# A change to a kernel

A Trainium2 kernel in raw Bass. Each change is traced through the code before it is run; then its result is given, and at the end why.

## The inputs

From the reference program:

~~~python
D_MODEL = 1024
BATCH = 1
SEQ = 512
DEPTH = 1
DEC_BATCH = 8
DEC_SEQ = 8
PAST_LEN = 1024
PAGE_SIZE = 128
N_META = 16
HEAD_DIM = 64
N_HEADS = D_MODEL // 128
N_KV = N_HEADS // 4
Q_PER_KV = N_HEADS // N_KV
WINDOW = 128
ATT_BLOCK = 128
GLA_HEADS = 4
GLA_DK = D_MODEL // 2
GLA_DV = D_MODEL
GLA_HK = GLA_DK // GLA_HEADS
GLA_HV = GLA_DV // GLA_HEADS
GLA_RANK = 16
GLA_TAU = 16.0
GLA_CHUNK = 64
N_GROUPS = 4
EXP_PER_GROUP = 8
N_EXPERTS = N_GROUPS * EXP_PER_GROUP
TOP_K = 2
D_EXPERT = D_MODEL // 4
DN_ALPHA = (2.0 * DEPTH) ** 0.25
DN_BETA = (8.0 * DEPTH) ** -0.25
EPS = 1e-5
IN_WIDTHS = (N_HEADS * HEAD_DIM, N_KV * HEAD_DIM, N_KV * HEAD_DIM, GLA_DK, GLA_DK, GLA_DV, GLA_RANK, GLA_DV, 2 * D_MODEL)
kernel_name = "hybrid_swa_gla_hmoe_decoder_step"
~~~

The reference program's inputs, by name, type and shape:

~~~text
x_prompt: float32 [1, 512, 1024]
x_sample: float32 [8, 8, 1024]
state_swa_k: float32 [1, 8, 128, 2, 64]
state_swa_v: float32 [1, 8, 128, 2, 64]
state_gla: float32 [1, 8, 4, 128, 256]
meta_tokens: float32 [16, 1024]
ln_emb_g: float32 [1024]
ln_emb_b: float32 [1024]
w_in: float32 [1, 1024, 5904]
b_gate: float32 [1, 2048]
attn_sink: float32 [1, 8]
w_alpha2: float32 [1, 16, 512]
b_alpha: float32 [1, 512]
gla_norm_g: float32 [1, 1024]
w_attn_br: float32 [1, 512, 1024]
w_gla_br: float32 [1, 1024, 1024]
w_out: float32 [1, 1024, 1024]
ln1_g: float32 [1, 1024]
ln1_b: float32 [1, 1024]
w_router_group: float32 [1, 1024, 4]
b_router_group: float32 [1, 4]
w_router_expert: float32 [1, 1024, 32]
b_router_expert: float32 [1, 32]
w_exp_gate: float32 [1, 32, 1024, 256]
w_exp_up: float32 [1, 32, 1024, 256]
w_exp_down: float32 [1, 32, 256, 1024]
ln2_g: float32 [1, 1024]
ln2_b: float32 [1, 1024]
~~~

## The kernel

This version passes the check below. Parts that the changes do not touch are left out, as marked.

~~~python
import concourse.bass as bass
from concourse import mybir
from contextlib import ExitStack
P = 128
D = 1024
KC = D // P
SEQ, NB_S, T_S, N_META = 512, 8, 8, 16
NS = NB_S * T_S
TQ = SEQ + NS
T = TQ + N_META
TILES = 5
ROWS = [P, P, P, P, NS]
ROWS_ALL = [P, P, P, P, NS + N_META]
HQ = TQ // 2
HA = T // 2
HEADS, N_KV, HD, WINDOW = 8, 2, 64, 128
GH, HK, HV = 4, 128, 256
CH = 64
NCH = SEQ // CH
RANK = 16
N_EXP, N_GRP, EPG, F = 32, 4, 8, 256
EPS = 1e-5
ALPHA = 2.0 ** 0.25
C_Q, C_K, C_V, C_GQ, C_GK, C_GV, C_GA, C_GR, C_GATE = 0, 512, 640, 768, 1280, 1792, 2816, 2832, 3856
MAX_PAIRS = 33
# ... lines 26 to 43 stand in the diff
VEC = {}
_at = 0
# ... lines 46 to 54 left out
def job_order():
# ... lines 56 to 84 left out
    for g in range(GH):
# ... lines 86 to 94 left out
        o += [(("sU", g, x), "V") for x in SU_ORDER]
    o += [(("gr", t, x), "A") for t in (3, 7) for x in range(2)]
    o += [(("yT", i, x), "V") for i in range(TILES) for x in range(2)]
# ... lines 98 to 106 stand in the diff
            o.append((("mix", 1, i), "V"))
        if i:
            o += [(("h1T", i - 1, 0), "A"), (("h1T", i - 1, 1), "V" if i == TILES else "A")]
    o.append((("rt", TILES - 1), "V"))
# ... lines 111 to 118 left out
def layout():
    at = {}
# ... lines 121 to 124 left out
        at[n] = top
        top += -(-w * 4 // 32) * 32
    at["end"] = top
    def inside(base, items):
        x = at[base]
        for n, w in items:
            at[n] = x
            x += -(-w * 4 // 32) * 32
        return x
# ... lines 134 to 151 left out
    at["wgu2"] = mid + 2 * GU + 2 * DN
    at["wd2"] = at["wgu2"] + GU
    assert at["wd2"] + DN <= at["yaT"]
    at["wgu3"], at["wd3"], at["wd4"] = at["ring"], at["ring"] + GU, at["ring"] + GU + DN
# ... lines 156 to 169 stand in the diff
    ALU, ACT, AX = mybir.AluOpType, mybir.ActivationFunctionType, mybir.AxisListType
# ... lines 171 to 174 left out
    for eng in "AV":
# ... lines 176 to 182 left out
    with ctx:
# ... lines 184 to 186 left out
        def sb(name, shape, dt=f32):
            n = 1
            for x in shape[1:]:
                n *= x
            views.append(name)
            ap = nc.alloc_sbuf_tensor_at(f"{name}_{len(views)}", [P, n], dt, offset=arena_base + AT[name])[:, :]
            if len(shape) == 3:
                ap = ap.rearrange("p (a b) -> p a b", b=shape[2])
            if len(shape) == 4:
                ap = ap.rearrange("p (a b c) -> p a b c", b=shape[2], c=shape[3])
            return ap
        def rounded(name, shape):
            return sb(name, shape, f32r)
        def sem(name):
            return ctx.enter_context(nc.semaphore(name))
        const = sb("const", [P, CONST_W])
        vec = sb("vec", [P, VEC_W])
        def cst(n):
            return const[:, CONST[n][0]:CONST[n][0] + CONST[n][1]]
# ... lines 206 to 208 left out
        bias = cst("bias").rearrange("p (h k c) -> p h k c", h=4, k=2)
        sbias = cst("sbias").rearrange("p (k c) -> p k c", k=2)
        lng, lnb = sb("lng", [P, D]), sb("lnb", [P, D])
        wrt = sb("wrt", [P, KC, 36])
        small = sb("small", [P, 256])
        ring = sb("ring", [P, RING + 2, SLOT])
        hx = sb("osb", [P, KC, T])
        ring_r = rounded("ring", [P, RING + 2, SLOT])
        hT_hi, hT_lo = rounded("hT", [P, KC, T]), rounded("osb", [P, KC, T])
        lo_r, lo_ln = rounded("hlo_r", [P, 5, T]), rounded("hlo_ln", [P, 3, T])
        gq, gk = sb("gq", [P, GH, TQ]), sb("gk", [P, GH, T])
        gq_flat = sb("gq", [P, GH * TQ])
        sg = sb("gq", [P, 8, TQ])
        gv = sb("gv", [P, TILES, D])
        yg_hi, yg_lo = rounded("gv", [P, 8, TQ]), rounded("gq", [P, 8, TQ])
        h, osb, mixT = sb("gv", [P, TILES, D]), sb("osb", [P, TILES, D]), sb("osb", [P, 8, TQ])
# ... lines 225 to 232 left out
        S, PT = sb("S", [P, 3, 512]), sb("PT", [P, 3, 4 * P])
        sbk, sbv, kbT = sb("sbk", [P, 8, P]), sb("sbv", [P, 8, P]), sb("kbT", [P, 8, P])
        stat = sb("stat", [P, 3, 16])
        kem, am = sb("kem", [P, 2, 5, P]), sb("am", [P, 2, 4 * P + NS])
        Sp, s0, kes = sb("Sp", [P, 9, 256]), sb("s0", [P, 8, 256]), sb("kes", [P, 8, P])
# ... lines 238 to 243 stand in the diff
        mv = small[:, 204:214].rearrange("p (i c) -> p i c", c=2)
        rstd = small[:, 214:224]
        epsc = small[:, 224:226]
        wgu = [[sb(f"wgu{2 * n + a}", [P, 2, KC, F]) for a in range(2)] for n in range(NSLOT)]
        wd = [[sb(f"wd{2 * n + a}", [P, 2, D]) for a in range(2)] for n in range(NSLOT)]
        Xg, XT, Yt = sb("Xg", [P, NX, D]), sb("XT", [P, KC, P]), sb("Yt", [P, NY, D])
        sil, act_, aT = sb("sil", [P, F]), sb("act", [P, F]), sb("aT", [P, 2, P])
        rowhot, onepair = sb("rowhot", [P, 10, P]), sb("onepair", [P, 10, 3, COLS])
# ... lines 252 to 258 stand in the diff
        wsel = ctx.enter_context(nc.sbuf_tensor("wsel", [P, 1], f32))
        rs_off = [0]
        rs_base = sb("rs", [P, 4 * TQ])
# ... lines 262 to 266 left out
        R = {}
# ... lines 268 to 273 left out
        psum = [ctx.enter_context(nc.psum_tensor(f"bank{n}", [P, 512], f32)) for n in range(NBANK)]
        last_bank = psum[NBANK - 1]
        def bank(key):
            return psum[INDEX[key] % NBANK]
        h_d = nc.dram_tensor("h_spill", [TILES * P, D], f32, kind="Internal").ap()
        h1_d = nc.dram_tensor("h1_rows", [TQ, D], f32, kind="Internal").ap()
        y_d = nc.dram_tensor("first_rows", [TQ, D], f32, kind="Internal").ap()
# ... lines 281 to 287 left out
        ln_in = sem("ln_in")
        wchunk = [sem(f"wchunk{n}") for n in range(RING)]
        psum_full = sem("psum_full")
        act_drained = sem("act_drained")
        dve_drained = sem("dve_drained")
# ... lines 293 to 307 left out
        yg_split = sem("yg_split")
# ... lines 309 to 314 stand in the diff
        dec_ready = sem("dec_ready")
        exp_ready = sem("exp_ready")
        qk_ready = sem("qk_ready")
# ... lines 318 to 323 stand in the diff
        s0_in = sem("s0_in")
# ... lines 325 to 333 left out
        h1_stored = sem("h1_stored")
# ... lines 335 to 347 left out
        gathered = [sem(f"gathered{n}") for n in range(NX)]
        y_sent = [sem(f"y_sent{n}") for n in range(NY)]
        idx_ready = sem("idx_ready")
        x_scaled, dn_half = sem("x_scaled"), sem("dn_half")
# ... lines 352 to 354 left out
        w_ready = sem("w_ready")
# ... lines 356 to 362 stand in the diff
        block = ctx.enter_context(nc.Block())
        def wait_job(eng, key):
            eng.wait_ge(act_drained if DRAINER[key] == "A" else dve_drained, DRAINS[key])
        def wait_inputs(eng):
            for i in range(TILES):
                eng.wait_ge(x_in[i], 32 if i == TILES - 1 else 16)
        def wait_full(eng, key):
            eng.wait_ge(psum_full, INDEX[key] + 1)
        def chunk_parts(n):
            slot = ring[:, PLACE[CHUNKS.index(n) % RING], :]
            w_in = A["w_in"][0].rearrange("(k p) n -> p k n", p=P)
            place = slot.rearrange("p (k n) -> p k n", n=256)
# ... lines 375 to 378 left out
            if n == "ga":
                place = slot[:, 0:KC * RANK].rearrange("p (k n) -> p k n", n=RANK)
                return place, [(place, w_in[:, :, C_GA:C_GA + RANK])]
            cols = {"kv": C_K, "gq": C_GQ, "gk": C_GK, "gv": C_GV, "gatesA": C_GATE, "gatesB": C_GATE + D}
# ... lines 383 to 394 left out
        def flat(n):
            w = KC * RANK if n == "ga" else 4 * 256 if n[:3] == "brA" else SLOT
            c, high = PLACE[CHUNKS.index(n) % RING], PLACE[RING + CHUNKS.index(n) % 2]
            return ring[:, c, 0:w], ring_r[:, c, 0:w], ring_r[:, high, 0:w]
        def parts(n):
            w = RANK if n == "ga" else 256
            _, low, high = flat(n)
# ... lines 402 to 420 stand in the diff
            eng.wait_ge(wchunk[c % RING], 16 * total)
        @block.sync
        def _(sp):
            def wo_half_in(x):
                w = A["w_out"][0].rearrange("(k p) n -> p k n", p=P)[:, :, 512 * x:512 * x + 512]
                for i in range(2):
                    sp.dma_start(wo_places[x][i].rearrange("p (k n) -> p k n", n=512), w[:, 4 * i:4 * i + 4, :])\
                      .then_inc(wo_in[x], 16)
            sp.dma_start(const[:, 0:384], A["const"][:, 0:384]).then_inc(const_in, 16)
            sp.dma_start(vec, A["vec"]).then_inc(const_in, 16)
            for c, n in enumerate(CHUNKS):
                if c == 0:
                    sp.wait_ge(x_in[2], 16)
                if c == 2:
                    wait_inputs(sp)
                if c >= RING:
                    wait_full(sp, LAST_USE[c - RING][1])
                for place, src in chunk_parts(n)[1]:
                    sp.dma_start(place, src).then_inc(wchunk[c % RING], 16)
                if n == "q1":
                    sp.dma_start(const[:, 384:CONST_W], A["const"][:, 384:CONST_W]).then_inc(tables_in, 16)
            wait_full(sp, ("gB", 7, 1))
            wo_half_in(0)
            wait_full(sp, ("bA", 7, 1))
            wo_half_in(1)
            def gate_up_in(e, n, a):
                for half, w in enumerate(("w_exp_gate", "w_exp_up")):
                    sp.dma_start(wgu[n][a][:, half], A[w][0][e, :, :].rearrange("e (p k) f -> p (e k) f", p=P))\
                      .then_inc(wg_in[n], 16)
            def down_in(e, n, a):
                sp.dma_start(wd[n][a][:, :, :], A["w_exp_down"][0][e, :, :].rearrange("e (p k) n -> p (e k) n", p=P))\
                  .then_inc(wd_in[n], 16)
            def expert(g, a):
# ... lines 454 to 471 stand in the diff
                n, k = use(g, NSLOT)
                sp.wait_ge(gu_full[n], k)
                for a in range(2):
                    gate_up_in(experts[a], n, a)
            def pair_down_in(g, experts):
                n, k = use(g, NSLOT)
                sp.wait_ge(dn_full[n], k)
# ... lines 479 to 485 left out
            sp.wait_ge(list_ready, 1)
            pairs = sp.value_load(lst[0:1, 128:129], min_val=FIXED + 1, max_val=MAX_PAIRS)
            with sp.Fori(FIXED, pairs) as g:
                both = [bass.ds(sp.value_load(lst[0:1, bass.ds(g * 2 + a, 1)], min_val=0, max_val=N_EXP - 1), 1)
# ... lines 490 to 495 stand in the diff
            pool.dma_start(w2[:, :], A["w_alpha2"][0]).then_inc(w2_in, 16)
            pool.dma_start(lng, A["ln_emb_g"].partition_broadcast(P)).then_inc(ln_in, 16)
            pool.dma_start(lnb, A["ln_emb_b"].partition_broadcast(P)).then_inc(ln_in, 16)
            for i in range(TILES):
                cols = slice(i * P, i * P + ROWS_ALL[i])
# ... lines 501 to 505 left out
            for b in range(2):
                k, vv = (("state_swa_k", 5), ("state_swa_v", 6))[b]
                s_in = A[k][0]
                pool.dma_start(O[vv][0][:, 0:WINDOW - T_S], s_in[:, T_S:WINDOW]).then_inc(out_done, 16)
                OUTS[0] += 1
            pool.dma_start(y_d[0:SEQ, :], A["x_prompt"][0]).then_inc(y_set, 16)
            pool.dma_start(y_d[SEQ:TQ, :], A["x_sample"].rearrange("b t d -> (b t) d")).then_inc(y_set, 16)
# ... lines 513 to 551 left out
            pool.dma_start(lng, A["ln2_g"][0].partition_broadcast(P)).then_inc(ln_in, 16)
            pool.dma_start(lnb, A["ln2_b"][0].partition_broadcast(P)).then_inc(ln_in, 16)
            pool.wait_ge(h1_stored, 16 * TILES)
            pool.wait_ge(y_set, 32)
            pool.wait_ge(tb_ready, 1)
            def hold(g):
                if not isinstance(g, int):
                    pool.sem_inc(pool_held, 1)
            def gather(g, rows):
                n, _ = x_place(g)
                pool.indirect_dma_start(out=Xg[:, n, :], out_offset=None, in_=h1_d[:, :],
                                        in_offset=bass.IndirectOffsetOnAxis(ap=rows, axis=0),
                                        bounds_check=TQ - 1, oob_is_err=False).then_inc(gathered[n], 16)
            def send(g, rows):
# ... lines 566 to 568 left out
                pool.indirect_dma_start(out=y_d[:, :], out_offset=bass.IndirectOffsetOnAxis(ap=rows, axis=0),
                                        in_=Yt[:, n, :], in_offset=None,
                                        bounds_check=TQ - 1, oob_is_err=False).then_inc(y_sent[n], 16)
            def previous(g, rows):
# ... lines 573 to 593 stand in the diff
            for g in range(FIXED):
                send(g, tbi[:, 1, g:g + 1])
                if g + NX <= FIXED:
# ... lines 597 to 624 stand in the diff
        @block.scalar
        def _(act):
            chain = [0]
            def link(ins):
                chain[0] += 1
                ins.then_inc(act_chain, 1)
                act.wait_ge(act_chain, chain[0])
# ... lines 632 to 644 left out
            def sums(i):
# ... lines 646 to 649 left out
                link(act.activation(gq_flat[0:r, 0:D], h[0:r, i, :], ACT.Square, bias=mv[0:r, i, 0:1],
                                    accum_out=mv[0:r, i, 1:2]))
# ... lines 652 to 665 left out
            def turned(i):
                r = ROWS_ALL[i]
                cols = slice(i * P, i * P + r)
# ... lines 669 to 746 left out
            for u in range(n + 2):
                if u < n:
# ... lines 749 to 757 left out
                    else:
                        pv = S[:, u % 3, 0:136]
# ... lines 760 to 792 left out
            for g in range(GH):
# ... lines 794 to 807 left out
                for i in range(5):
# ... lines 809 to 812 left out
                    ins = act.activation(junk[0:r, :], osb[0:r, i, g * HV:g * HV + HV], ACT.Square,
                                         accum_out=ss[0:r, 4 * i + g:4 * i + g + 1])
# ... lines 815 to 821 left out
            for i in range(TILES):
                cols = slice(i * P, i * P + ROWS[i])
                wait_job(act, ("yT", i, 1))
                act.activation(yg_hi[:, :, cols], sg[:, :, cols], ACT.Copy).then_inc(yg_high, 1)
            act.wait_ge(sp_out, 16 * GH)
            act.wait_ge(s0_out, 16 * GH)
            act.activation(ya_hi, yaT, ACT.Copy).then_inc(ya_high, 1)
            for y in range(4):
                if y:
                    high(f"gatesB{y}")
                for name, dst, o in (("gA", sgA, 0), ("gB", sgB, 8)):
                    for n in range(4):
                        m, x = 2 * y + n // 2, n % 2
                        if y:
                            wait_job(act, ("bB", m - 2, x))
                        drain((name, m, x), dst[:, n, :], bank((name, m, x))[:, 0:HQ], func=ACT.Sigmoid,
                              bias=vc("bgate")[:, o + m:o + m + 1])
# ... lines 839 to 844 stand in the diff
                    for x in range(2 if i < TILES else 0):
# ... lines 846 to 859 left out
            def drain_xt(g):
# ... lines 861 to 864 left out
                act.activation(xv, xv, ACT.Copy, scale=ALPHA / 2).then_inc(x_scaled, 1)
# ... lines 866 to 871 left out
            def drain_at(g):
                act.wait_ge(at_full, g + 1)
                act.activation(aT, psum[4][:, 0:F].rearrange("p (k c) -> p k c", k=2), ACT.Copy).then_inc(at_done, 1)
            def step(ins, g, n):
                ins.then_inc(z_step, 1)
                act.wait_ge(z_step, 5 * g - 5 + n)
            def squares(g):
# ... lines 879 to 885 stand in the diff
                step(act.activation(epsc[:, 1:2], epsc[:, 0:1], ACT.Silu), g, 5)
# ... lines 887 to 889 left out
            for g in range(FIXED):
                if g + 1 < FIXED:
                    silu(g + 1)
# ... lines 893 to 900 stand in the diff
                silu(g)
                drain_at(g)
                squares(g)
                drain_xt(g + 1)
        @block.vector
        def _(dve):
            chain = [0]
            def link(ins):
                chain[0] += 1
                ins.then_inc(dve_chain, 1)
                dve.wait_ge(dve_chain, chain[0])
            def half_statistics(buf, i, r, x):
                link(dve.bn_stats(bst[0:r, i, 6 * x:6 * x + 6], buf[0:r, i, 512 * x:512 * x + 512]))
# ... lines 914 to 946 left out
            def turned(i):
                r = ROWS_ALL[i]
                wait_full(dve, ("hT", i, 1))
                cols = slice(i * P, i * P + r)
                for k in range(4):
                    ins = dve.tensor_scalar(hx[:, 4 + k, cols], bank(("hT", i, 1))[:, k * P:k * P + r],
                                            vc("embg")[:, 4 + k:5 + k], vc("embb")[:, 4 + k:5 + k], ALU.mult, ALU.add)
# ... lines 954 to 1017 left out
                        dve.scalar_tensor_tensor(c, bank(key)[:, 0:w], HK ** -0.5 if n == "gq" else 1.0, c, ALU.mult,
                                                 ALU.mult).then_inc(dve_drained, 1)
# ... lines 1020 to 1164 left out
            for i in range(TILES):
                r = ROWS[i]
                for x in range(2):
# ... lines 1168 to 1170 left out
                    dve.tensor_tensor(sv, bank(key)[:, :].rearrange("p (k c) -> p k c", k=4)[:, :, 0:r], sv, ALU.mult)\
                       .then_inc(dve_drained, 1)
            for i in range(TILES):
                cols = slice(i * P, i * P + ROWS[i])
                dve.wait_ge(yg_high, i + 1)
# ... lines 1176 to 1181 stand in the diff
                for n in range(4):
                    key = ("bA", 2 * y + n // 2, n % 2)
                    wait_full(dve, key)
                    wait_job(dve, ("gA", 2 * y + n // 2, n % 2))
# ... lines 1186 to 1191 stand in the diff
                    wait_full(dve, key)
                    wait_job(dve, ("gB", m, x))
                    wait_job(dve, ("bA", m, x))
                    link(dve.tensor_tensor(sgB[:, n, :], bank(key)[:, 0:HQ], sgB[:, n, :], ALU.mult))
                    dve.tensor_tensor(mixT[:, m, x * HQ:x * HQ + HQ], sgA[:, n, :], sgB[:, n, :], ALU.add)\
# ... lines 1197 to 1202 stand in the diff
            link(dve.memset(R["lg"], 0.0))
            dve.wait_ge(h_back, 16 * TILES)
            dve.wait_ge(ln_in, 64)
            def logits(i):
                r = ROWS[i]
                key = ("rt", i)
# ... lines 1209 to 1226 stand in the diff
                else:
                    normalise(1, h1, i, r).then_inc(h1_normal, 1)
                    logits(3)
# ... lines 1230 to 1234 left out
                    ins.then_inc(dve_drained, 1)
                link(dve.tensor_tensor(h1[0:r, i, :], h1[0:r, i, :], lng[0:r, :], ALU.mult))
                dve.tensor_tensor(h1[0:r, i, :], h1[0:r, i, :], lnb[0:r, :], ALU.add).then_inc(h1_ready, 1)
            logits(4)
            wait_job(dve, ("rt", 4))
# ... lines 1240 to 1282 left out
            dve.tensor_scalar(R["cnt"], bank(key)[:, 0:32], 1.0, 0.5, ALU.max, ALU.subtract).then_inc(dve_drained, 1)
# ... lines 1284 to 1292 left out
            link(dve.scalar_tensor_tensor(v3("V", 32), pos, 63.5, R["nt"].rearrange("p (i e) -> p i e", i=1)
                                          .broadcast_to([P, TILES, 32]), ALU.is_gt, ALU.mult))
            dve.tensor_tensor(v3("V", 32), v3("V", 32), pos, ALU.add).then_inc(dve_drained, 1)
# ... lines 1296 to 1300 left out
            link(dve.tensor_scalar(R["pair"], R["slot"], 63.5, 1.0 / P, ALU.subtract, ALU.mult))
            link(dve.tensor_scalar(R["pair"], R["pair"], ROUND, ROUND, ALU.add, ALU.subtract))
            link(dve.scalar_tensor_tensor(R["p10"], R["pair"], -float(P), R["slot"], ALU.mult, ALU.add))
# ... lines 1304 to 1310 stand in the diff
            pair_values(0).then_inc(hot_ready, 1)
# ... lines 1312 to 1314 left out
            link(ins)
# ... lines 1316 to 1322 stand in the diff
            link(dve.tensor_reduce(R["gsum"], v3("eg", 4), AX.X, ALU.add))
# ... lines 1324 to 1330 left out
            dve.tensor_scalar(R["eg1"], R["eg1"], cst("plow"), float(N_EXP - 1), ALU.add, ALU.min).then_inc(ids_ready, 1)
# ... lines 1332 to 1335 left out
            rows, second, prompt = (R["t320"][:, a * COLS:b * COLS] for a, b in ((0, 2), (2, 3), (3, 4)))
            link(dve.tensor_copy(rows, bank(key)[:, 0:2 * COLS]))
            dve.wait_ge(tb_ready, 1)
            dve.sem_inc(dve_drained, 1)
            link(dve.scalar_tensor_tensor(second, rows[:, 0:COLS], float(PAD_ROW), rows[:, COLS:2 * COLS], ALU.add, ALU.subtract))
            dve.tensor_copy(tbi[:, 2, :], second)
            link(dve.tensor_scalar(prompt, second, float(SEQ), float(2 * PAD_ROW), ALU.is_lt, ALU.mult))
            dve.scalar_tensor_tensor(tbi[:, 3, :], second, -float(SEQ), prompt, ALU.add, ALU.add).then_inc(finish_ready, 1)
            link(dve.tensor_scalar(lst[0:1, 128:129], R["inc"][0:1, 31:32], float(FIXED + 1), None, ALU.add))
# ... lines 1345 to 1351 stand in the diff
            def drain_xt(g):
                dve.wait_ge(xt_full, g + 1)
                dve.tensor_copy(XT[:, 4:8, :], psum[1][:, :].rearrange("p (k c) -> p k c", k=4)).then_inc(xt_dve, 1)
# ... lines 1355 to 1359 left out
            def scaled(g, weight):
# ... lines 1361 to 1365 left out
                dve.scalar_tensor_tensor(yv[:, 0:512], psum[5][:, :], weight, xv[:, 0:512], ALU.mult, ALU.add)
# ... lines 1367 to 1383 stand in the diff
                dve.wait_ge(u_done, g)
                dve.scalar_tensor_tensor(Ut, Ut, z_stat[:, 6:7], lnb, ALU.mult, ALU.add).then_inc(z_ready, 1)
# ... lines 1386 to 1388 left out
            dve.wait_ge(ln_in, 96)
            for g in range(FIXED):
                if g + 1 < FIXED:
# ... lines 1392 to 1400 stand in the diff
                dve.tensor_copy(wsel[:, 0:1], tbw[:, bass.ds(g, 1)]).then_inc(w_ready, 1)
# ... lines 1402 to 1408 stand in the diff
            def open_bank(key):
# ... lines 1410 to 1416 left out
            def split_product(out, stat, mov, first, last):
                (sh, sl), (mh, ml) = stat, mov
                pe.matmul(out, sh, mh, start=first, stop=False)
                pe.matmul(out, sh, ml, start=False, stop=False)
                return pe.matmul(out, sl, mh, start=False, stop=last)
# ... lines 1422 to 1662 left out
            for y in range(4):
# ... lines 1664 to 1668 left out
                for n, (high, low), nk in (("A", (ya_hi, ya_lo), 4), ("B", (yg_hi, yg_lo), 8)):
# ... lines 1670 to 1675 left out
                    for m, x, cols in blocks:
                        bk = open_bank(("b" + n, m, x))
                        t = slice(x * HQ, x * HQ + HQ)
                        for kc in range(nk):
                            ins = split_product(bk[:, 0:HQ], (wh[:, kc, cols], wl[:, kc, cols]),
                                                (high[:, kc, t], low[:, kc, t]), kc == 0, kc == nk - 1)
                        full(ins)
            wait_job(pe, ("bB", 7, 1))
            pe.wait_ge(wrt_in, 16 * 2)
# ... lines 1685 to 1695 stand in the diff
                wait_job(pe, ("h1T", i, 1))
                bk = open_bank(("rt", i))
                r = ROWS[i]
                for kc in range(KC):
# ... lines 1700 to 1708 stand in the diff
                    mix_job(1, i)
# ... lines 1710 to 1794 left out
            pairs = pe.value_load(lst[0:1, 128:129], min_val=FIXED + 1, max_val=MAX_PAIRS)
# ... lines 1796 to 1800 left out
def constants():
    import numpy as np
    c = np.zeros((P, CONST_W), np.float32)
    def put(n, a):
        o, w = CONST[n]
        c[:, o:o + w] = np.asarray(a, np.float32).reshape(a.shape[0], -1) if a.shape[0] == P else a
# ... lines 1807 to 1814 left out
    put("scan", np.tile(scan, (P, 1)))
# ... lines 1816 to 1833 left out
    put("i4", np.tile(np.arange(4) - 99.0, (P, 1)))
    put("i8", np.tile(np.arange(8) - 99.0, (P, 1)))
    tok = p[:, None] + P * np.arange(TILES)[None, :]
    put("i4v", np.where((tok < TQ)[:, :, None], np.arange(4) - 99.0, 0.0).reshape(P, 20))
# ... lines 1838 to 1844 stand in the diff
    put("eid", np.tile(first, (P, 1)))
    put("e31", np.tile(P * 16 - 64 - first, (P, 1)))
# ... lines 1847 to 1852 left out
def kernel(**inputs):
# ... lines 1854 to 1862 left out
    def put(n, a):
        v[:, VEC[n][0]:VEC[n][0] + VEC[n][1]] = a
    sink = _np.asarray(inputs["attn_sink"])[0]
    put("sink", _np.broadcast_to(sink, (P, HEADS)))
    put("ssink", _np.tile(_np.repeat(sink.reshape(2, 4), T_S, axis=1), (1, 4)).T)
# ... lines 1868 to 1880 left out
    O = [nc.dram_tensor(f"out_{i}", shape, _mybir.dt.float32, kind="ExternalOutput").ap()
# ... lines 1882 to 1885 left out
~~~

## The check

Each version is built for the chip and then run in the instruction-level simulator with its race detector on. The run must end, and the outputs must be finite and agree with the reference within bounds. A version can fail by a data race, a semaphore race, a deadlock, NaN or inf, wrong values, a read of memory that it has not written, or a refusal by the build. The simulator fills memory that was never written with NaN and refuses most reads of bytes that still belong to an earlier tile.

## Change 1, to the kernel above

~~~diff
--- before.py
+++ after.py
@@ -26,18 +26,19 @@
 FIXED = 15
 NSLOT = 3
 COLS = MAX_PAIRS + 1
-NX, NY = 4, 1
+NX, NY, NP = 3, 1, 2
 ROUND = 12582912.0
 PAD_ROW = 4096
 NBANK = 8
 RING = 4
 SLOT = KC * 256
 PLACE = [0, 1, 2, 4, 3, 5]
+OUT_PLACE = [0, 1, 2, 3]
 CONST = {}
 _at = 0
 for _n, _w in (("ident", 128), ("tri", 128), ("ones", 128), ("scan", T), ("bias", 2048), ("sbias", 272),
                ("cmask", 64), ("smask", 64), ("bmask", 8), ("i4", 4), ("i8", 8), ("i4v", 20), ("inval", 10), ("restart", 160), ("vals", 10), ("pid", 1), ("plow", 1), ("eid", 32), ("e31", 32),
-               ("iota", 128)):
+               ("iota", COLS), ("place", 128)):
     CONST[_n] = (_at, _w)
     _at += _w
 CONST_W = _at
@@ -98,9 +99,10 @@
     for y in range(4):
         for n, eng in (("gA", "A"), ("gB", "A"), ("bA", "V"), ("bB", "V")):
             o += [((n, m, x), eng) for m in (2 * y, 2 * y + 1) for x in range(2)]
+    o.append((("mix", 0, 0), "V"))
     for i in range(TILES + 1):
-        if i < TILES:
-            o.append((("mix", 0, i), "V"))
+        if i + 1 < TILES:
+            o.append((("mix", 0, i + 1), "V"))
         if i >= 2:
             o.append((("rt", i - 2), "V"))
         if i < TILES:
@@ -156,14 +158,14 @@
     assert at["wd4"] + DN <= mid
     at["wgu4"], at["onepair"] = at["osb"], at["osb"] + GU
     assert at["onepair"] + 4 * 10 * 3 * COLS <= at["R"]
-    inside("h1", [("Xg", NX * D), ("Yt", NY * D)])
+    inside("h1", [("Xg", NX * D), ("Yt", NY * D), ("Pv1", D)])
     at["wgu5"], at["wd5"] = at["h1T"], at["h1T"] + GU
     assert at["wd5"] + DN <= top
     inside("yaT", [("sil", F), ("act", F), ("aT", F), ("Ut", D)])
     at["XT"] = at["rowhot"] = at["const"] + 4 * CONST["bias"][0]
     assert at["XT"] % 32 == 0 and at["rowhot"] + 4 * 10 * P <= at["const"] + 4 * CONST["cmask"][0]
-    at["Pv"] = at["XT"] + 4 * KC * P
-    assert at["Pv"] + 4 * D <= at["const"] + 4 * CONST["sbias"][0]
+    at["Pv0"] = at["XT"] + 4 * KC * P
+    assert at["Pv0"] + 4 * D <= at["const"] + 4 * CONST["sbias"][0]
     return at
 def decoder_kernel(nc, A, O):
     f32, i32 = mybir.dt.float32, mybir.dt.int32
@@ -238,6 +240,8 @@
         qz, junk = sb("qz", [P, 576]), sb("junk", [P, 256])
         sgA, sgB = sb("sgA", [P, 4, HQ]), sb("sgB", [P, 4, HQ])
         h1 = sb("h1", [P, TILES, D])
+        mix_hi, mix_lo = rounded("gv", [P, 8, TQ]), rounded("osb", [P, 8, TQ])
+        wo_hi = [rounded(n, [P, 2, SLOT]) for n in ("hT", "gq")]
         fin, em = small[:, 0:68].rearrange("p (g c) -> p g c", c=17), small[:, 68:104].rearrange("p (g c) -> p g c", c=9)
         ss, rr = small[:, 104:124], small[:, 124:144]
         bst = small[:, 144:144 + 60].rearrange("p (i c) -> p i c", c=12)
@@ -252,7 +256,7 @@
         tbi = ctx.enter_context(nc.sbuf_tensor("tbi", [P, 4, COLS], i32))
         tbw = ctx.enter_context(nc.sbuf_tensor("tbw", [P, COLS], f32))
         w2 = ctx.enter_context(nc.sbuf_tensor("w2", [RANK, GH * HK], f32))
-        Pv, Ut = sb("Pv", [P, D]), sb("Ut", [P, D])
+        Pv, Ut = [sb(f"Pv{n}", [P, D]) for n in range(NP)], sb("Ut", [P, D])
         z_stat = small[:, 204:212]
         lst = ctx.enter_context(nc.sbuf_tensor("lst", [1, 132], i32))
         idx = ctx.enter_context(nc.sbuf_tensor("idx", [P, 4, 2], i32))
@@ -309,6 +313,7 @@
         ya_high = sem("ya_high")
         ya_split = sem("ya_split")
         wo_in = [sem("wo_in0"), sem("wo_in1")]
+        wo_high, wo_split, mix_high, mix_split = sem("wo_high"), sem("wo_split"), sem("mix_high"), sem("mix_split")
         spilled = sem("spilled")
         h_back = sem("h_back")
         log_ready = sem("log_ready")
@@ -318,6 +323,7 @@
         state_in = sem("state_in")
         rows_moved = sem("rows_moved")
         y_set = sem("y_set")
+        all_stored = sem("all_stored")
         max_ready = sem("max_ready")
         p_exp = sem("p_exp")
         p_norm = sem("p_norm")
@@ -356,7 +362,7 @@
         y_rows = sem("y_rows")
         out_done = sem("out_done")
         finish_ready = sem("finish_ready")
-        prev_in = sem("prev_in")
+        prev_in = [sem(f"prev_in{n}") for n in range(NP)]
         z_sum, z_step, z_sq, z_ready, u_done = sem("z_sum"), sem("z_step"), sem("z_sq"), sem("z_ready"), sem("u_done")
         z_added, z_rstd, rows_out = sem("z_added"), sem("z_rstd"), sem("rows_out")
         OUTS = [0]
@@ -402,19 +408,25 @@
             return [ap.rearrange("p (k n) -> p k n", n=w) for ap in (high, low)]
         def wait_split(eng, n):
             eng.wait_ge(w_split, CHUNKS.index(n) + 1)
-        wo_places = [[ring[:, PLACE[0], :], ring[:, PLACE[1], :]], [ring[:, PLACE[2], :], ring[:, PLACE[RING], :]]]
+        wo_places = [[ring[:, OUT_PLACE[2 * x + i], :] for i in range(2)] for x in range(2)]
         def use(g, n):
             return (g % n, g // n) if isinstance(g, int) else (FIXED % n, g + (FIXED // n - FIXED))
         def x_place(g):
             return (g % NX, g // NX) if isinstance(g, int) else (FIXED % NX, g + (FIXED // NX - FIXED))
         def y_place(g):
             return (g % NY, g // NY) if isinstance(g, int) else (FIXED % NY, g + (FIXED // NY - FIXED))
+        def prev_place(g):
+            return (g % NP, (g + 1) // NP) if isinstance(g, int) else (FIXED % NP, g + ((FIXED + 1) // NP - FIXED))
+        def wait_previous(eng, g):
+            n, k = prev_place(g)
+            eng.wait_ge(prev_in[n], k * 16)
         def wait_y_free(eng, g):
             n, k = y_place(g)
             if not isinstance(g, int) or k:
                 eng.wait_ge(y_sent[n], k * 16)
-        def wo(x, kc):
-            return wo_places[x][kc // 4][:, kc % 4 * 512:kc % 4 * 512 + 512]
+        def wo_parts(x, kc):
+            at, i, c = OUT_PLACE[2 * x + kc // 4], kc // 4, slice(kc % 4 * 512, kc % 4 * 512 + 512)
+            return wo_hi[x][:, i, c], ring_r[:, at, c]
         def wait_chunk(eng, n):
             c = CHUNKS.index(n)
             total = sum(len(chunk_parts(m)[1]) for k, m in enumerate(CHUNKS[:c + 1]) if k % RING == c % RING)
@@ -454,18 +466,20 @@
                 return slice(g + 16 * a, g + 16 * a + 1)
             wait_full(sp, ("bB", 7, 1))
             sp.wait_ge(h_back, 16 * TILES)
-            for a in range(2):
-                gate_up_in(expert(0, a), 0, a)
+            gate_up_in(expert(0, 0), 0, 0)
+            wait_full(sp, ("mix", 0, TILES - 1))
+            gate_up_in(expert(0, 1), 0, 1)
+            wait_full(sp, ("mix", 1, TILES - 1))
             for a in range(2):
                 down_in(expert(0, a), 0, a)
-            gate_up_in(expert(1, 0), 1, 0)
-            down_in(expert(1, 0), 1, 0)
-            wait_full(sp, ("mix", 1, TILES - 1))
-            gate_up_in(expert(1, 1), 1, 1)
-            down_in(expert(1, 1), 1, 1)
+            for a in range(2):
+                gate_up_in(expert(1, a), 1, a)
+            for a in range(2):
+                down_in(expert(1, a), 1, a)
+            wait_full(sp, ("rt", TILES - 1))
+            sp.wait_ge(gathered[0], 16)
             gate_up_in(expert(2, 0), 2, 0)
             down_in(expert(2, 0), 2, 0)
-            wait_full(sp, ("rt", TILES - 1))
             gate_up_in(expert(2, 1), 2, 1)
             down_in(expert(2, 1), 2, 1)
             def pair_gate_up_in(g, experts):
@@ -490,6 +504,8 @@
                         for a in range(2)]
                 pair_gate_up_in(g, both)
                 pair_down_in(g, both)
+            sp.wait_ge(rows_out, pairs * 32)
+            sp.sem_inc(all_stored, 1)
         @block.gpsimd
         def _(pool):
             wait_inputs(pool)
@@ -573,21 +589,22 @@
                 n, k = y_place(g - 1) if isinstance(g, int) else (FIXED % NY, g + (FIXED // NY - FIXED - 1))
                 pool.wait_ge(y_sent[n], k * 16 + 16)
                 hold(g)
-                if not isinstance(g, int) or g > 1:
-                    pool.wait_ge(z_sq, g - 1)
+                n, k = prev_place(g)
+                pool.indirect_dma_start(out=Pv[n], out_offset=None, in_=y_d[:, :],
+                                        in_offset=bass.IndirectOffsetOnAxis(ap=rows, axis=0),
+                                        bounds_check=TQ - 1, oob_is_err=False).then_inc(prev_in[n], 16)
+            def finish(g, prompt, sample):
+                if not isinstance(g, int) or g:
+                    pool.wait_ge(z_ready, g)
                     hold(g)
-                    pool.wait_ge(u_done, g - 1)
-                    hold(g)
-                pool.indirect_dma_start(out=Pv, out_offset=None, in_=y_d[:, :],
-                                        in_offset=bass.IndirectOffsetOnAxis(ap=rows, axis=0),
-                                        bounds_check=TQ - 1, oob_is_err=False).then_inc(prev_in, 16)
-            def finish(g, prompt, sample):
-                pool.wait_ge(z_ready, g)
-                hold(g)
-                pool.indirect_dma_start(out=O[0][0], out_offset=bass.IndirectOffsetOnAxis(ap=prompt, axis=0), in_=Ut,
+                    rows = Ut
+                else:
+                    pool.wait_ge(ln_in, 96)
+                    rows = lng
+                pool.indirect_dma_start(out=O[0][0], out_offset=bass.IndirectOffsetOnAxis(ap=prompt, axis=0), in_=rows,
                                         in_offset=None, bounds_check=SEQ - 1, oob_is_err=False).then_inc(rows_out, 16)
                 pool.indirect_dma_start(out=O[1].rearrange("b t d -> (b t) d"),
-                                        out_offset=bass.IndirectOffsetOnAxis(ap=sample, axis=0), in_=Ut,
+                                        out_offset=bass.IndirectOffsetOnAxis(ap=sample, axis=0), in_=rows,
                                         in_offset=None, bounds_check=NS - 1, oob_is_err=False).then_inc(rows_out, 16)
             for g in range(NX):
                 gather(g, tbi[:, 0, g:g + 1])
@@ -597,28 +614,27 @@
                     gather(g + NX, tbi[:, 0, g + NX:g + NX + 1])
                 if g == 0:
                     pool.wait_ge(finish_ready, 1)
+                if g:
+                    finish(g - 1, tbi[:, 2, g - 1:g], tbi[:, 3, g - 1:g])
                 previous(g + 1, tbi[:, 2, g + 1:g + 2])
-                if g:
-                    finish(g, tbi[:, 2, g:g + 1], tbi[:, 3, g:g + 1])
+            finish(FIXED - 1, tbi[:, 2, FIXED - 1:FIXED], tbi[:, 3, FIXED - 1:FIXED])
             pairs = pool.value_load(lst[0:1, 128:129], min_val=FIXED + 1, max_val=MAX_PAIRS)
             with pool.Fori(FIXED, pairs) as g:
                 n, k = x_place(g)
                 pool.wait_ge(gathered[n], k * 16 + 16)
                 wait_y_free(pool, g)
                 hold(g)
-                pool.wait_ge(prev_in, g * 16)
+                wait_previous(pool, g)
                 hold(g)
-                pool.wait_ge(rows_out, g * 32 - 32)
+                pool.wait_ge(rows_out, g * 32)
                 hold(g)
                 pool.tensor_copy(idx[:, :, :], tbi[:, :, bass.ds(g, 2)]).then_inc(idx_ready, 1)
                 pool.wait_ge(idx_ready, g + (1 - FIXED))
                 hold(g)
                 send(g, idx[:, 1, 0:1])
                 gather(g + 1, idx[:, 0, 1:2])
+                finish(g, idx[:, 2, 0:1], idx[:, 3, 0:1])
                 previous(g + 1, idx[:, 2, 1:2])
-                finish(g, idx[:, 2, 0:1], idx[:, 3, 0:1])
-                pool.wait_ge(rows_out, g * 32)
-                hold(g)
             pool.wait_ge(out_done, 16 * OUTS[0])
             pool.wait_ge(sp_out, 16 * GH)
             pool.wait_ge(s0_out, 16 * GH)
@@ -839,6 +855,24 @@
                     high(f"br{name[1]}{y}")
                 if y < 3:
                     high(f"gatesA{y + 1}")
+            def out_high(x):
+                act.wait_ge(wo_in[x], 32)
+                for i in range(2):
+                    act.activation(wo_hi[x][:, i, :], wo_places[x][i], ACT.Copy).then_inc(wo_high, 1)
+            def mixed_high(i):
+                cols = slice(i * P, i * P + ROWS[i])
+                act.activation(mix_hi[:, :, cols], mixT[:, :, cols], ACT.Copy).then_inc(mix_high, 1)
+            wait_full(act, ("gB", 7, 1))
+            out_high(0)
+            wait_full(act, ("bB", 7, 0))
+            wait_job(act, ("bB", 7, 0))
+            mixed_high(0)
+            mixed_high(1)
+            wait_full(act, ("bB", 7, 1))
+            out_high(1)
+            wait_job(act, ("bB", 7, 1))
+            for i in range(2, TILES):
+                mixed_high(i)
             for i in range(TILES + 1):
                 if i:
                     r = ROWS[i - 1]
@@ -879,7 +913,7 @@
                 step(act.activation(epsc[:, 1:2], epsc[:, 0:1], ACT.Sqrt), g, 1)
                 act.wait_ge(z_sum, g)
                 for x in range(2):
-                    step(act.activation(last_bank[:, :], Pv[:, 512 * x:512 * x + 512], ACT.Square, bias=z_stat[:, 0:1],
+                    step(act.activation(last_bank[:, :], Pv[prev_place(g)[0]][:, 512 * x:512 * x + 512], ACT.Square, bias=z_stat[:, 0:1],
                                         accum_out=z_stat[:, 1 + x:2 + x]), g, 2 + x)
                 step(act.activation(z_stat[:, 4:5], z_stat[:, 1:2], ACT.Identity, scale=1.0 / D, bias=epsc[:, 0:1]), g, 4)
                 act.activation(z_stat[:, 5:6], z_stat[:, 2:3], ACT.Sqrt, scale=1.0 / D, bias=z_stat[:, 4:5]).then_inc(z_sq, 1)
@@ -893,8 +927,9 @@
                 drain_at(g)
                 if g + 2 <= FIXED:
                     drain_xt(g + 2)
-                if g:
-                    squares(g)
+                if g > 1:
+                    squares(g - 1)
+            squares(FIXED - 1)
             act.wait_ge(list_ready, 1)
             pairs = act.value_load(lst[0:1, 128:129], min_val=FIXED + 1, max_val=MAX_PAIRS)
             with act.Fori(FIXED, pairs) as g:
@@ -1176,6 +1211,11 @@
                 dve.tensor_tensor(yg_lo[:, :, cols], sg[:, :, cols], yg_hi[:, :, cols], ALU.subtract).then_inc(yg_split, 1)
             dve.wait_ge(ya_high, 1)
             dve.tensor_tensor(ya_lo, yaT, ya_hi, ALU.subtract).then_inc(ya_split, 1)
+            def out_low(x):
+                for i in range(2):
+                    dve.wait_ge(wo_high, 2 * x + i + 1)
+                    dve.tensor_tensor(ring_r[:, OUT_PLACE[2 * x + i], :], wo_places[x][i], wo_hi[x][:, i, :], ALU.subtract)\
+                       .then_inc(wo_split, 1)
             for y in range(4):
                 low(f"brA{y}")
                 low(f"brB{y}")
@@ -1186,6 +1226,8 @@
                     dve.tensor_tensor(sgA[:, n, :], bank(key)[:, 0:HQ], sgA[:, n, :], ALU.mult).then_inc(dve_drained, 1)
                 if y < 3:
                     low(f"gatesA{y + 1}")
+                else:
+                    out_low(0)
                 for n in range(4):
                     m, x = 2 * y + n // 2, n % 2
                     key = ("bB", m, x)
@@ -1197,6 +1239,15 @@
                        .then_inc(dve_drained, 1)
                 if y < 3:
                     low(f"gatesB{y + 1}")
+            def mixed_low(i):
+                cols = slice(i * P, i * P + ROWS[i])
+                dve.wait_ge(mix_high, i + 1)
+                dve.tensor_tensor(mix_lo[:, :, cols], mixT[:, :, cols], mix_hi[:, :, cols], ALU.subtract).then_inc(mix_split, 1)
+            mixed_low(0)
+            mixed_low(1)
+            out_low(1)
+            for i in range(2, TILES):
+                mixed_low(i)
             lg = R["lg"].rearrange("p (i b) -> p i b", b=36)
             wait_full(dve, ("mix", 0, 0))
             dve.tensor_copy(R["val"][:, 0:10], cst("vals"))
@@ -1209,18 +1260,23 @@
                 wait_full(dve, key)
                 dve.tensor_tensor(lg[0:r, i, :], bank(key)[0:r, 0:36], vc("brout")[0:r, :], ALU.add)\
                    .then_inc(dve_drained, 1)
+            def half_row(x, i):
+                r = ROWS[i]
+                key = ("mix", x, i)
+                wait_full(dve, key)
+                hv = h1[0:r, i, 512 * x:512 * x + 512]
+                dve.scalar_tensor_tensor(hv, hv, ALPHA, bank(key)[0:r, :], ALU.mult, ALU.add)\
+                   .then_inc(dve_drained, 1)
+                wait_job(dve, key)
+                half_statistics(h1, i, r, x)
+            half_row(0, 0)
             for i in range(TILES):
                 r = ROWS[i]
-                for x in range(2):
-                    key = ("mix", x, i)
-                    wait_full(dve, key)
-                    hv = h1[0:r, i, 512 * x:512 * x + 512]
-                    dve.scalar_tensor_tensor(hv, hv, ALPHA, bank(key)[0:r, :], ALU.mult, ALU.add)\
-                       .then_inc(dve_drained, 1)
-                    if x == 0 and i >= 2:
-                        logits(i - 2)
-                    wait_job(dve, key)
-                    half_statistics(h1, i, r, x)
+                if i + 1 < TILES:
+                    half_row(0, i + 1)
+                if i >= 2:
+                    logits(i - 2)
+                half_row(1, i)
                 statistics(i, r)
                 if i < TILES - 1:
                     link(normalise(1, h1, i, r))
@@ -1304,7 +1360,7 @@
             def ten(ap, n):
                 return ap.rearrange("p (c n) -> p c n", n=1).broadcast_to([P, ap.shape[1], n])
             hot = R["hot"].rearrange("p (c n) -> p c n", n=COLS)
-            link(dve.tensor_tensor(hot, cst("iota")[:, 0:COLS].rearrange("p (c n) -> p c n", c=1)
+            link(dve.tensor_tensor(hot, cst("iota").rearrange("p (c n) -> p c n", c=1)
                                    .broadcast_to([P, 10, COLS]), ten(R["pair"], COLS), ALU.is_equal))
             def pair_values(n):
                 return dve.tensor_tensor(onepair[:, :, n, :], hot, ten(R["val"][:, 10 * n:10 * n + 10], COLS), ALU.mult)
@@ -1316,7 +1372,7 @@
             link(dve.tensor_tensor(R["val"][:, 10:20], R["val"][:, 0:10], R["e10"], ALU.mult))
             pair_values(1).then_inc(hot_ready, 1)
             for n in range(2):
-                dve.tensor_tensor(rowhot[:, 5 * n:5 * n + 5, :], cst("iota").rearrange("p (c n) -> p c n", c=1)
+                dve.tensor_tensor(rowhot[:, 5 * n:5 * n + 5, :], cst("place").rearrange("p (c n) -> p c n", c=1)
                                   .broadcast_to([P, 5, P]), ten(R["p10"][:, 5 * n:5 * n + 5], P), ALU.is_equal)\
                    .then_inc(hot_ready, 1)
             dve.wait_ge(rt_exp, 1)
@@ -1345,7 +1401,9 @@
             key = ("tbw",)
             wait_full(dve, key)
             dve.tensor_copy(tbw[:, :], last_bank[:, 0:COLS])
-            dve.memset(Pv, 0.0)
+            dve.wait_ge(h1_stored, 16 * TILES)
+            for n in range(NP):
+                dve.memset(Pv[n], 0.0)
             dve.tensor_copy(lst[0:1, 0:128], last_bank[0:1, P:2 * P]).then_inc(dve_drained, 1)
             wait_job(dve, key)
             dve.sem_inc(list_ready, 1)
@@ -1367,17 +1425,18 @@
                 dve.wait_ge(dn_full[n], k + 1)
                 dve.scalar_tensor_tensor(yv[:, 512:D], psum[6][:, :], weight, xv[:, 512:D], ALU.mult, ALU.add)\
                    .then_inc(y_rows, 1)
-            def finished(g):
-                dve.wait_ge(prev_in, g * 16)
+            def added(g):
+                pv = Pv[prev_place(g)[0]]
+                wait_previous(dve, g)
                 dve.wait_ge(y_rows, g + 1)
-                dve.scalar_tensor_tensor(Pv, Pv, 1.0, Yt[:, y_place(g)[0], :], ALU.mult, ALU.add,
-                                         accum_out=z_stat[:, 3:4]).then_inc(z_added, 1)
+                dve.scalar_tensor_tensor(pv, pv, 1.0, Yt[:, y_place(g)[0], :], ALU.mult, ALU.add, accum_out=z_stat[:, 3:4])\
+                   .then_inc(z_added, 1)
                 dve.wait_ge(z_added, g)
                 dve.tensor_scalar(z_stat[:, 0:1], z_stat[:, 3:4], -1.0 / D, None, ALU.mult).then_inc(z_sum, 1)
-                if not isinstance(g, int) or g > 1:
-                    dve.wait_ge(rows_out, g * 32 - 32)
+            def normal(g):
+                dve.wait_ge(rows_out, g * 32)
                 dve.wait_ge(z_sum, g)
-                dve.scalar_tensor_tensor(Ut, Pv, z_stat[:, 0:1], lng, ALU.add, ALU.mult).then_inc(u_done, 1)
+                dve.scalar_tensor_tensor(Ut, Pv[prev_place(g)[0]], z_stat[:, 0:1], lng, ALU.add, ALU.mult).then_inc(u_done, 1)
                 dve.wait_ge(z_sq, g)
                 dve.reciprocal(z_stat[:, 6:7], z_stat[:, 5:6]).then_inc(z_rstd, 1)
                 dve.wait_ge(z_rstd, g)
@@ -1392,9 +1451,13 @@
                     gate(g + 1)
                 if g + 2 <= FIXED:
                     drain_xt(g + 2)
+                if g > 1:
+                    added(g - 1)
                 scaled(g, tbw[:, g:g + 1])
-                if g:
-                    finished(g)
+                if g > 1:
+                    normal(g - 1)
+            added(FIXED - 1)
+            normal(FIXED - 1)
             pairs = dve.value_load(lst[0:1, 128:129], min_val=FIXED + 1, max_val=MAX_PAIRS)
             with dve.Fori(FIXED, pairs) as g:
                 dve.wait_ge(y_rows, g)
@@ -1402,7 +1465,8 @@
                 gate(g)
                 dve.wait_ge(w_ready, g + (1 - FIXED))
                 scaled(g, wsel[:, 0:1])
-                finished(g)
+                added(g)
+                normal(g)
                 drain_xt(g + 1)
         @block.tensor
         def _(pe):
@@ -1685,11 +1749,13 @@
             def mix_job(x, i):
                 bk = open_bank(("mix", x, i))
                 r = ROWS[i]
+                cols = slice(i * P, i * P + r)
+                pe.wait_ge(mix_split, i + 1)
                 if i == 0:
-                    pe.wait_ge(wo_in[x], 32)
+                    pe.wait_ge(wo_split, 2 * x + 2)
                 for kc in range(KC):
-                    ins = pe.matmul(bk[0:r, :], mixT[:, kc, i * P:i * P + r], wo(x, kc), start=(kc == 0),
-                                    stop=(kc == KC - 1))
+                    ins = split_product(bk[0:r, :], (mix_hi[:, kc, cols], mix_lo[:, kc, cols]), wo_parts(x, kc), kc == 0,
+                                        kc == KC - 1)
                 full(ins)
             def router_job(i):
                 wait_job(pe, ("h1T", i, 0))
@@ -1700,9 +1766,10 @@
                     ins = pe.matmul(bk[0:r, 0:36], h1T[:, kc, i * P:i * P + r], wrt[:, kc, :], start=(kc == 0),
                                     stop=(kc == KC - 1))
                 full(ins)
+            mix_job(0, 0)
             for i in range(TILES + 1):
-                if i < TILES:
-                    mix_job(0, i)
+                if i + 1 < TILES:
+                    mix_job(0, i + 1)
                 if i >= 2:
                     router_job(i - 2)
                 if i < TILES:
@@ -1838,7 +1905,12 @@
     put("inval", np.tile((tok >= TQ) * 64.0 * 200, (1, 2)))
     put("restart", np.tile(np.arange(5 * N_EXP) % 5 != 0, (P, 1)) * 1.0)
     put("vals", np.concatenate([tok, tok], axis=1) - float(PAD_ROW))
-    put("iota", np.tile(np.arange(P), (P, 1)))
+    put("iota", np.tile(np.arange(COLS), (P, 1)))
+    at = np.arange(64)
+    row = 32 * (at // 32) + 4 * (at % 8) + at // 8 % 4
+    place = np.zeros(P)
+    place[row], place[64 + row] = at, 64 + at
+    put("place", np.tile(place, (P, 1)))
     put("pid", np.where(p < N_EXP, -1, (p - N_EXP) // 2)[:, None])
     put("plow", np.where(p < N_EXP, p // 2 + 16 * (p % 2), 0)[:, None])
     first = P * (np.arange(N_EXP) % 16) + 64 * (np.arange(N_EXP) // 16)
~~~

### Trace

**Step 1. The hunks in order.**
- Constants: `NX` 4→3, `NP = 2`, `OUT_PLACE`, `iota` narrowed to `COLS` = 34, new `place` (128).
- `job_order`: `mix 0 0` moves to the front, then `mix 0 i+1`.
- Layout: `Pv1` inside `h1`, `Pv0` in the bias constants.
- Views `mix_hi` (gv), `mix_lo` (osb), `wo_hi` (hT, gq). `Pv` becomes a list.
- Semaphores `wo_high`, `wo_split`, `mix_high`, `mix_split`, `all_stored`, `prev_in[2]`.
- Helpers `prev_place`, `wait_previous`, `wo_parts`.
- sync: expert loads reordered, with a final wait on `rows_out`.
- gpsimd: `previous` loses two waits; `finish` lags by one and also runs for pair 0.
- scalar: `out_high`, `mixed_high`, `squares` one pair later.
- vector: `out_low`, `mixed_low`, `half_row`, `added`/`normal`, `place`, Pv memsets.
- tensor: split mix products and a new order. Constants: the `place` permutation.

**Step 2. Space and aliases.** `h1` holds 5·D words. `Xg` 3·D + `Yt` D + `Pv1` D is also 5·D, so it fits exactly. `OUT_PLACE` [0,1,2,3] equals the old PLACE[0], PLACE[1], PLACE[2], PLACE[4] = 0,1,2,3. The constants grow by 34 words (136 bytes); the total cannot be formed. `Pv1` lies on h1 tile 4, and `dve.wait_ge(h1_stored, 16 * TILES)` now precedes the memset. The gathers into `Xg` already wait for `h1_stored` and `tb_ready`.

**Step 3. Can `mix_hi` overwrite `yg_hi`, also in gv, while bB matmuls read it?** Both are [P, 8, TQ] at one base. `mixed_high(0)` and `(1)` write columns 0–255 after `wait_full(act, ("bB", 7, 0))`. The job still possible, bB 7 1, reads columns 288–575. Columns 256 on are written after `wait_full(act, ("bB", 7, 1))`. The source is complete for columns 0–287 through `wait_job(act, ("bB", 7, 0))`, and for the rest through bB 7 1. Disjoint or ordered.

**Step 4. `wo_hi`.** Half 0 lies in hT, whose gate readers end at gB 7 1, and `wait_full(act, ("gB", 7, 1))` stands before `out_high(0)`. Half 1 lies in gq, where `yg_lo` is read until bB 7 1; that wait stands before `out_high(1)`. `wo_high` reaches 2, then 4; `out_low(x)` waits for 2x+i+1. `wo_split` reaches 2 and 4; PE waits for 2x+2. `mixed_low` writes `mix_lo` over `mixT` element for element, after `mix_high` i+1, so the scalar read is finished.

Is there a cycle? Vector stops in `out_low(0)` for `wo_high`. Scalar needs only `wo_in[0]` and gB 7 1, and its gate drains wait for bB 4 and 5, already drained. Then scalar waits for bB 7 0, which vector drains after `out_low(0)`. No cycle.

**Step 5. Operands of the mix product.** Stationary is [128, r] with r = 128 or 64; moving is 512 columns, one bank. `start` is true only on the first of 24 matmuls, so the bank's bits are cleared once per group, as the Trainium skill's PSUM page asks. `wo_parts` picks kc//4 and kc%4·512, the old layout. Both DVE inputs start at partition 0.

**Step 6. Job order.** The list gives mix00, mix01, mix10, mix02, mix11, h1T 0, mix03, rt0, mix12. PE runs `mix_job(0, 0)`, then per i: mix(0,i+1), router(i-2), mix(1,i). Vector runs half_row(0,0), then half_row(0,i+1), logits(i-2), half_row(1,i). At i = 4 both give rt2, mix14. The last trip keeps rt3 before h1T 4. PE's mix10 needs `wo_split` 4, and vector supplies it before `mixed_low(2)`. The orders agree.

**Step 7. Expert loads against the new live buffers.** The addresses of `mid`, hT, gq and gv are left out. `wgu0` is loaded after bB 7 1, `wgu1` after mix 0 4 (when `wo_hi[0]` is free), the rest after mix 1 4. The printed bound `wd4 + DN <= mid` puts `mid` at ring slot 4 or later. If it is slot 4, `wgu0` fills slots 4 and 5 exactly, and the next 16384 bytes could be hT's 18944. The order of loads agrees with such a map, though the deciding lines are not printed. `gathered[0] >= 16` on sync depends on the gather issued after `tb_ready`, which needs no expert-2 weights.

**Step 8. `Xg` with three slots.** Gathers 0, 1, 2 come first, then g+3 after `send(g)`, up to 15 at g = 12. Pair 15 uses slot 0, its 6th gather: 96. The loop expects k = 15−10 = 5, so 5·16+16 = 96. Transposing g+2 in trip g needs a gather issued in pool trip g−1, whose send needs only `scaled(g-1)`. This advances.

**Step 9. Does `previous` overwrite a `Pv` in use, now that its two waits are gone?** `previous(g+1)` fills slot (g+1)%2, last used by pair g−1. Just before it, `finish(g-1)` waits `z_ready >= g-1`. That increment comes from the last `Ut` operation, behind `u_done` and `z_sq`, so both readers are done. For g = 1, `finish(0)` has no such wait, but slot 0 is then unused. The memsets precede `scaled(0)`, whose `y_rows` the sends follow. In the loop, pairs 15 and 16 both use slot 1: counts 8 and 9, matching g−7. `previous(16)` follows the wait on `z_ready` 15.

**Step 10. `rows_out`.** `finish(0)` adds 32, so `normal(g)` waiting g·32 means finishes 0 to g−1. Trip 1: 32. Middle, normal(7): 224. normal(14): 448, needing finish(13), issued in pool trip 14. Pool then runs finish(14), and the loop at 15 waits 480. At the end sync waits pairs·32, exactly the total. Each finish follows the `normal` that consumed the previous count, so no other increment can meet a wait. `idx` is rewritten only after the gather, send, prev and rows_out counts.

Does `finish(0)` send `lng` to real rows? A second visit in pair 0 would need experts 0 and 16 for one token, in different groups of eight. The selection lines are left out. With no second visit, the entry is 4096 in column 2 and 3584 in column 3, both out of bounds and dropped. A real second visit in pair 0 would already have been lost before the change, since `finish` began at 1. `lng` is complete through `ln_in` 96.

**Step 11. `added` before `scaled`.** `added(g-1)` waits for `previous(g-1)` (pool trip g−2) and `y_rows` g, then reads `Yt`. Its own `z_added` wait stands before `scaled(g)` overwrites `Yt`. `z_stat` 0 and 3 are rewritten only after `normal(g-2)` ended its `z_sq` and `u_done` waits. Scalar runs `squares(g-1)` in trip g, with step counts still starting at pair 1 and ending at 14 before the loop. Nothing waits backwards.

**Step 12. `place`.** For at in 0–63, row = 32·(at//32)+4·(at%8)+(at//8)%4 is one-to-one, with each half kept, so each expert keeps its 64 rows. `rowhot` permutes every table built from it alike. `iota` is used at 34 columns, its new width.

**Step 13. Weighing.** No printed line yields a fault. The riskiest access is `previous(g+1)` into the reused `Pv` slot, closed by `pool.wait_ge(z_ready, g)` in the preceding `finish`. What remains is the unprinted map around `mid`, with a race on `wo_hi` or `mix_hi` the likeliest failure. A pass is forecast.

Verdict before the run: it passes the check (chance of passing: 82 in 100).

### Result

The version passed the check. It also gave the right result on a Trainium2 chip.

## Why change 1 passed

A near version failed with a data race:

~~~text
RaceCondition: Single-core race (core 0)
WRITE(Yt_73_121) without proper synchronization with prior op READ(Yt_73_121) that updates rows_out to 32, but this WRITE only waited on rows_out >= 0. The prior op is SDMA packets on SWDGE queue 0 (qPoolDynamic) engines 0,1,2,3,4,5,6,7,8,9,10,11,12,13,14,15 (#64 on engine 0).
Prior Instruction I-543 :  PL DMACopy out=[dt.float32@out_1_set:[[1024, 64], [1, 1024]]] in=[dt.float32@Yt_73_121_set:[[1024, 128], [1, 1024]], dt.int32@tbi_set+102:[[136, 128], [1, 1]], R[Pool_val_63_541]] queue=qPoolDynamic mode=Copy oob_is_err=False cce_op=AluOpType.bypass single_packet=False ant_dge_precooked=False  update:S[rows_out]+=16
[cut]
~~~

From that version to this one:

~~~diff
--- before.py
+++ after.py
@@ -598,5 +598,8 @@
                     pool.wait_ge(z_ready, g)
                     hold(g)
-                rows = Yt[:, 0, :] if isinstance(g, int) and g == 0 else Ut
+                    rows = Ut
+                else:
+                    pool.wait_ge(ln_in, 96)
+                    rows = lng
                 pool.indirect_dma_start(out=O[0][0], out_offset=bass.IndirectOffsetOnAxis(ap=prompt, axis=0), in_=rows,
                                         in_offset=None, bounds_check=SEQ - 1, oob_is_err=False).then_inc(rows_out, 16)
~~~

The easiest place to break is the new `finish(0)`. Pair 0 has nothing to finish if it holds no second visit, but `finish(0)` must still add 32 to `rows_out`, so that `normal(g)` can wait for `g * 32` and the loop for the same count. Its two DMAs therefore need some source buffer.

In trip 1 the pool queue runs `send(1)`, then `finish(0)`. In trip 2 the vector queue runs `added(1)`, `scaled(2)`, `normal(1)`. `scaled(2)` rewrites the only `Yt` slot (`NY` is 1), while the first vector wait on `rows_out`, for 32, stands later, in `normal(1)`.

The near version sourced `finish(0)` from `Yt[:, 0, :]`. The message names that pair: I-543 reads `Yt` into `out_1` and takes `rows_out` to 32, and a write of `Yt` waited only for `rows_out >= 0`. That the write is `scaled(2)` is likely; the message prints no id for it. `y_sent` covers the send's DMA, not this one.

`rows = lng` removes that read. `lng` gets its last printed write from the `ln2_g` load, and `pool.wait_ge(ln_in, 96)` orders it before the read; later uses only read it. Pair 0's indices are out of bounds if it holds no second visit, so nothing lands. The rule, from the message: an engine's write must wait for the DMA that still reads its bytes.

The trace in hindsight. Steps 10 and 11 decide this place. Step 10 has `finish(0)` read `lng` behind `ln_in` 96 and counts `rows_out` correctly: 32, 224, 448, then 480 at the loop. Step 11 orders the read of `Yt` in `added(g-1)` before `scaled(g)`. Neither asks why the source may not be `Yt`, which was the narrow point. The riskiest access named in step 13, the reused `Pv` slot, is sound.

Step 7 guessed the address of `mid`. Step 9 leaned on the unprinted wait in `send`. Step 10 left the selection lines open, so whether pair 0 can hold a second visit is unshown in the print. The pass settles these doubts for the tested inputs only.

To carry over. When a dummy DMA is added only to keep a semaphore count even, check who next writes its source buffer and whether that writer waits for this DMA's completion, not only for an earlier DMA's count on the same buffer.
